# A change to a kernel

A Trainium2 kernel in raw Bass. Each change is traced through the code before it is run; then its result is given, and at the end why.

## The inputs

From the reference program:

~~~python
D_MODEL = 1024
BATCH = 1
SEQ = 512
DEPTH = 2
GRID_W = 64
CTX_LEN = 256
HEAD_DIM = 64
D_MIX = D_MODEL
A_HEADS = D_MIX // (2 * HEAD_DIM)
A_DIM = A_HEADS * HEAD_DIM
B_Q_HEADS = D_MIX // (2 * HEAD_DIM)
B_KV_HEADS = max(1, B_Q_HEADS // 4)
B_Q_DIM = B_Q_HEADS * HEAD_DIM
B_KV_DIM = B_KV_HEADS * HEAD_DIM
C_HEADS = D_MIX // HEAD_DIM
C_DIM = C_HEADS * HEAD_DIM
EVEN_SPLITS = (3 * A_DIM, A_DIM, A_HEADS, A_HEADS, A_HEADS, A_HEADS, B_Q_DIM, B_KV_DIM, B_KV_DIM)
IN_EVEN = sum(EVEN_SPLITS)
IN_ODD = 3 * C_DIM
SHORT_CONV = 3
DELTA_CHUNK = 64
Q_BLOCK = 128
NA_ROWS_MAX = 8
NA_COLS = 16
ROPE_THETA = 10000.0
N_EXPERTS = 16
EXPERT_FF = D_MODEL
EC_CAPACITY = 2
N_EVEN = (DEPTH + 1) // 2
N_ODD = DEPTH // 2
EPS = 1e-6
F32 = jnp.float32
kernel_name = 'hybrid_deltanet_gqa_natten_ecmoe_dit'
~~~

The reference program's inputs, by name, type and shape:

~~~text
x: float32 [1, 512, 1024]
c: float32 [1, 1024]
ctx: float32 [1, 256, 1024]
c_ctx: float32 [1024]
ada_w: float32 [2, 1024, 6144]
ada_b: float32 [2, 6144]
ln1_g: float32 [2, 1024]
ln2_g: float32 [2, 1024]
even_w_in: float32 [1, 1024, 2848]
even_conv_w: float32 [1, 3, 1536]
even_a_log: float32 [1, 2, 8]
even_dt_bias: float32 [1, 2, 8]
even_out_norm_g: float32 [1, 64]
even_q_norm_g: float32 [1, 64]
even_k_norm_g: float32 [1, 64]
even_w_out: float32 [1, 1024, 1024]
odd_w_in: float32 [1, 1024, 3072]
odd_rpb: float32 [1, 16, 15, 31]
odd_w_out: float32 [1, 1024, 1024]
router_w: float32 [2, 1024, 16]
expert_w_gate: float32 [2, 16, 1024, 1024]
expert_w_up: float32 [2, 16, 1024, 1024]
expert_w_down: float32 [2, 16, 1024, 1024]
final_norm_g: float32 [1024]
~~~

## The kernel

This version passes the check below. Parts that the changes do not touch are left out, as marked.

~~~python
from contextlib import ExitStack
import numpy as np
import concourse.bass as bass
from concourse import mybir
from concourse.alu_op_type import AluOpType as ALU
ACT = mybir.ActivationFunctionType
AX = mybir.AxisListType.X
F32 = mybir.dt.float32
P = 128
D = 1024
KT = D // P
CTX, LAT = 256, 512
TOK = CTX + LAT
CT, LT = CTX // P, LAT // P
NT = CT + LT
HD = 64
# ... lines 17 to 98 left out
        self.eng, self.sem, self.count = eng, sem, 0
# ... lines 100 to 109 left out
def bc(ap, shape):
    return ap.broadcast_to(shape)
def build(nc, t, out):
    ctx = ExitStack()
    with ctx:
        def sb(name, words):
            return ctx.enter_context(nc.sbuf_tensor(name + "_sb", [P, words], F32))
        def sem(name):
            return ctx.enter_context(nc.semaphore(name))
        ps = ctx.enter_context(nc.psum_tensor("ps", [P, 8, 512], F32))
        hs = sb("h", NT * D)
        H = hs[:, :].rearrange("p (t d) -> p t d", t=NT)
# ... lines 122 to 134 left out
        AT = scale_t[:, :].rearrange("p (w v k) -> p w v k", w=2, v=2)
        stat_t = sb("stats", 32)
        eps_t = sb("eps", 2)
        EPSC, ONE = eps_t[:, 0:1], eps_t[:, 1:2]
# ... lines 139 to 141 left out
        def region(first, words, pattern=None, **kw):
            assert first + words <= WORK, (first, words, WORK)
            ap = work[:, first:first + words]
            return ap.rearrange(pattern, **kw) if pattern else ap
# ... lines 146 to 153 left out
        def add(kind, *args):
# ... lines 155 to 171 left out
        dve_step, pool_step = sem("dve_step"), sem("pool_step")
# ... lines 173 to 214 left out
        def ada_rows_dve(dve, l, r, bank):
# ... lines 216 to 218 left out
            nc.vector.tensor_tensor(ROWS[:, r, :], ps[:, bank, :], ROWS[:, r, :], ALU.add).then_inc(rows_ok, 1)
# ... lines 220 to 248 left out
        def norm_act(act, n, tiles, junk, ctx_too, w, A, ready):
# ... lines 250 to 258 left out
            nc.scalar.activation(stat_t[:, 8 + tiles[0]:8 + NT], stat_t[:, tiles[0]:NT], ACT.Sqrt,
                                 bias=EPSC, scale=1.0 / D).then_inc(rt_ok, 1)
# ... lines 261 to 264 left out
            for k in range(KT):
                act.wait_ge(tr_ok, KT * runs + k + 1)
                nc.scalar.activation(A[:, k, 0:CTX], ps[:, 2 * (k % 2) + 1, 0:CTX], ACT.Identity,
                                     scale=AT[:, w, 1, k:k + 1], bias=modT[:, 1, 3 * w, k:k + 1]) \
                    .then_inc(ac_ok, 1)
        def norm_dve(dve, n, tiles, xn, w, A, by_column=False):
            runs, tiles0, ctx0 = before(n)
            dve.wait_ge(rt_ok, runs + 1)
            nc.vector.reciprocal(stat_t[:, 16 + tiles[0]:16 + NT], stat_t[:, 8 + tiles[0]:8 + NT]).then_inc(rc_ok, 1)
# ... lines 274 to 281 left out
            for k in range(KT):
# ... lines 283 to 287 left out
                nc.vector.tensor_scalar(dst, src, AT[:, w, 0, k:k + 1], modT[:, 0, 3 * w, k:k + 1],
                                        ALU.mult, ALU.add).then_inc(am_ok, 1)
        def norm_pe(pe, n, tiles, xn, ctx_too):
            runs, tiles0, ctx0 = before(n)
            pe.wait_ge(xn_ok, tiles0 + len(tiles))
            for k in range(KT):
# ... lines 294 to 297 left out
                for tt in tiles:
                    bank, col = (2 * (k % 2) + 1, tt * P) if tt < CT else (2 * (k % 2), (tt - CT) * P)
# ... lines 300 to 310 left out
        ZS = region(11776, NT * 512, "p (t n) -> p t n", t=NT)
# ... lines 312 to 331 left out
        GO = region(30440, 64)
        CW = region(30504, CONV_TILES * 3, "p (c w) -> p c w", w=3)
        YC = H
# ... lines 335 to 391 left out
        def proj_act(act):
            for j in range(NT, 3 * NT):
                tt = j % NT
                projected(act, j // NT, tt)
                if j < 2 * NT:
                    nc.scalar.copy(QKB[:, tt, 0:512], ps[:, j % 4, :]).then_inc(tp_act, 1)
                else:
                    nc.scalar.activation(ZS[:, tt, :], ps[:, j % 4, :], ACT.Silu).then_inc(tp_act, 1)
# ... lines 400 to 409 left out
        def gates_dve(dve, step):
            dve.wait_ge(tp_dve, NT)
            dve.wait_ge(qtp_load, 16 * 7)
            nc.vector.tensor_tensor(v4(LA), AB[:, :, :, 0, :],
                                    bc(DTB.rearrange("p (d h) -> p d h", d=2).unsqueeze(1), [P, NT, 2, 8]),
                                    ALU.add).then_inc(ab_x, 1)
            dve.wait_ge(ab_e, 5)
            step(nc.vector.scalar_tensor_tensor(LA, LA, 0.0, TMPE, ALU.max, ALU.add))
            nc.vector.scalar_tensor_tensor(LA.rearrange("p (t m) -> p t m", t=NT),
                                           LA.rearrange("p (t m) -> p t m", t=NT), -1.0,
                                           bc(ALOG.unsqueeze(1), [P, NT, 16]), ALU.mult, ALU.mult).then_inc(ab_la, 1)
            step(nc.vector.tensor_scalar(v4(TMPG), GB[:, :, :, 1, :], 1.0, None, ALU.add))
            nc.vector.reciprocal(GB[:, :, :, 1, :], v4(TMPG)).then_inc(ab_beta, 1)
# ... lines 423 to 428 left out
        def gates_act(act):
# ... lines 430 to 433 left out
            nc.scalar.activation(TMPE, TMPG, ACT.Exp, scale=-1.0).then_inc(ab_e, 1)
            nc.scalar.activation(ALOG, ALOG, ACT.Exp).then_inc(ab_e, 1)
            nc.scalar.activation(GB[:, :, :, 1, :], AB[:, :, :, 1, :], ACT.Exp, scale=-1.0).then_inc(ab_e, 1)
            act.wait_ge(ab_e, 4)
            nc.scalar.activation(TMPE, TMPE, ACT.Ln, bias=ONE).then_inc(ab_e, 1)
# ... lines 439 to 460 left out
        def bnorm_act(act):
            act.wait_ge(tp_dve, NT)
            act.wait_ge(tp_act, NT)
            for tt in range(NT):
                if tt >= 2:
                    act.wait_ge(bss_ok, tt - 1)
                nc.scalar.activation(SQJ[:, tt % 2, :], QKB[:, tt, :], ACT.Square).then_inc(bsq_ok, 1)
            act.wait_ge(bss_ok, NT)
            nc.scalar.activation(SS[:, 64:124], SS[:, 0:60], ACT.Sqrt, bias=EPSC, scale=1.0 / HD).then_inc(brt_ok, 1)
        def bnorm_dve(dve, step):
            for tt in range(NT):
                dve.wait_ge(bsq_ok, tt + 1)
                nc.vector.tensor_reduce(SS[:, tt * 10:tt * 10 + 10], SQJ[:, tt % 2, :].rearrange(
                    "p (h d) -> p h d", d=HD), AX, ALU.add).then_inc(bss_ok, 1)
# ... lines 475 to 477 left out
            for tt in range(NT):
# ... lines 479 to 495 left out
                nc.vector.tensor_tensor(x2, T[2], T[3], ALU.add).then_inc(bqk_ok, 1)
# ... lines 497 to 514 left out
        def btrans_act(act):
            act.wait_ge(qtp_zero, 1)
            for tt in range(NT):
# ... lines 518 to 520 left out
                nc.scalar.copy(KTB[:, tt * P:(tt + 1) * P], ps[:, 2 * (tt % 2) + 1, 0:P]).then_inc(bqt_act, 1)
# ... lines 522 to 524 left out
        def gqa_pe(pe):
# ... lines 526 to 546 left out
            for n in range(ITEMS):
# ... lines 548 to 554 left out
                for c in range(nk):
                    bank, col = (4 + c // 4, c % 4 * P) if nk > 2 else (4 + c, 0)
# ... lines 557 to 567 left out
        def gqa_dve(dve, step):
# ... lines 569 to 574 left out
            def tile_out(tt):
                dve.wait_ge(gq_exp, 8 * tt + 8)
                nc.vector.reciprocal(RINV[:, 8 * tt:8 * tt + 8], RSUM[:, 8 * tt:8 * tt + 8]).then_inc(gq_rinv, 1)
# ... lines 578 to 584 left out
            for n in range(ITEMS + 1):
                if n < ITEMS:
# ... lines 587 to 589 left out
                    nc.vector.tensor_reduce(NEGM[:, n % 2:n % 2 + 1],
                                            ps[:, 2 * (n % 2):2 * (n % 2) + 2, :].rearrange("p b n -> p (b n)")[:, 0:keys(n)],
                                            AX, ALU.max, negate=True).then_inc(gq_max, 1)
# ... lines 593 to 599 left out
        def gqa_act(act):
            for n in range(ITEMS + 1):
# ... lines 602 to 609 left out
                if n >= 1:
# ... lines 611 to 614 left out
                    if keys(m) > CTX:
                        nc.scalar.copy(PT[:, m % 2, 512:768], ps[:, 5, 0:256]).then_inc(gq_pta, 1)
                    else:
                        nc.scalar.copy(PT[:, m % 2, P:2 * P], ps[:, 5, 0:P]).then_inc(gq_pta, 1)
# ... lines 619 to 624 left out
        def conv_pe(pe):
            def back(c):
# ... lines 627 to 631 left out
                for tt in range(NT):
                    bank, col = (b, (tt - CT) * P) if tt >= CT else (b + 1, tt * P)
# ... lines 634 to 648 left out
        def conv_act(act):
# ... lines 650 to 653 left out
            for c in range(CONV_TILES + 3):
                if c < CONV_TILES:
# ... lines 656 to 658 left out
                    nc.scalar.copy(XS[:, c % 2, 1:1 + CTX], ps[:, 2 * (c % 2) + 1, 0:CTX])
                    nc.scalar.copy(XS[:, c % 2, 2 + CTX:2 + TOK], ps[:, 2 * (c % 2), :]).then_inc(cv_x, 1)
                if 1 <= c <= CONV_TILES:
# ... lines 662 to 665 left out
                    nc.scalar.activation(CC[:, m % 3, 0:CTX], CV[:, m % 2, 0:CTX], ACT.Silu)
                    nc.scalar.activation(CC[:, m % 3, CTX:TOK], CV[:, m % 2, CTX + 1:TOK + 1], ACT.Silu).then_inc(cv_s, 1)
                    if c == CONV_TILES - 1:
                        dnorm_roots_act(act)
                if c >= 3:
                    m = c - 3
                    act.wait_ge(cv_tr, m + 1)
                    nc.scalar.copy(QKVT[:, 0:CT, m * P:(m + 1) * P],
                                   ps[:, 5 + 2 * (m % 2), 0:CTX].rearrange("p (t n) -> p t n", n=P)).then_inc(cv_outa, 1)
                if c == CONV_TILES - 2:
                    dnorm_act(act)
        def conv_dve(dve):
# ... lines 678 to 680 left out
            for g in (0, 1 + CTX, XW - 1):
                last = nc.vector.memset(XS[:, :, g:g + 1], 0.0)
            last.then_inc(cv_zero, 1)
            for c in range(CONV_TILES + 2):
                if c < CONV_TILES:
# ... lines 686 to 690 left out
                    step(nc.vector.scalar_tensor_tensor(y, x[:, 1:n + 1], CW[:, c, 1:2], y, ALU.mult, ALU.add))
                    nc.vector.scalar_tensor_tensor(y, x[:, 2:n + 2], CW[:, c, 2:3], y, ALU.mult, ALU.add).then_inc(cv_c, 1)
                if c >= 2:
                    m = c - 2
                    dve.wait_ge(cv_tr, m + 1)
                    nc.vector.tensor_copy(QKVT[:, CT:NT, m * P:(m + 1) * P],
# ... lines 697 to 699 left out
                elif c == CONV_TILES - 1:
                    dnorm_roots_dve(dve, step)
                    dnorm_scale_dve(dve, 0)
                elif c >= CONV_TILES:
# ... lines 704 to 706 left out
        ORDER = [(0, 0), (1, 1), (1, 0), (0, 1), (2, 0), (5, 1), (3, 0), (4, 1), (4, 0), (3, 1), (5, 0), (2, 1)]
# ... lines 708 to 724 left out
        S = region(30504, 1024, "p (d q n) -> p d q n", d=2, q=4)
        DO = heads(31528, HD)
        ATB = region(5120, 2048, "p (b h n) -> p b h n", b=2, h=8)
        RR, VN = heads(7168, HD), heads(7680, HD)
# ... lines 729 to 734 left out
            return RMS[g % 2]
        def EB(n):
            return EBS[n % 4]
        def attn(i, h):
            if i < FIRST:
# ... lines 740 to 745 stand in the diff
        (dn_e, dn_rb, dn_t, dn_kt, dn_qt, dn_rm, dn_eye, dn_v, dn_wd, dn_lp, dn_la, dn_ld, dn_cp, dn_cd, dn_ktl, dn_ok, dn_ra) = (
            sem("dn_" + n) for n in "e rb t kt qt rm eye v wd lp la ld cp cd ktl ok ra".split())
        GT_, V32_, G64_, VAB_ = range(4)
        def lp(stage, g, t_, d=1):
            return 12 * g + ((t_ + 1, 2 + t_ + 1)[stage] if stage < G64_ else 4 * (stage - 1) + 2 * t_ + d + 1)
        def lv(stage, g, t_):
            return 8 * g + 2 * stage + t_ + 1
        def lv2(stage, t_):
            return 2 * stage + t_ + 1
# ... lines 755 to 776 left out
        def dnorm_act(act):
            act.wait_ge(cv_outd, AK // P)
            act.wait_ge(cv_outa, AK // P)
            for tt in range(NT):
                if tt >= 2:
                    act.wait_ge(head_ss, tt - 1)
                nc.scalar.activation(DJ(tt), QKVT[:, tt, 0:AK].rearrange("p (w n) -> p w n", w=2), ACT.Square).then_inc(head_sq, 1)
        def dnorm_roots_act(act):
            act.wait_ge(head_ss, NT)
            nc.scalar.activation(DSS[:, 1, :], DSS[:, 0, :], ACT.Sqrt, bias=EPSC).then_inc(head_rt, 1)
            nc.scalar.activation(DSILU, EPSC, ACT.Silu)
        def dnorm_sums_dve(dve):
            for tt in range(NT):
                dve.wait_ge(head_sq, tt + 1)
                nc.vector.tensor_reduce(DSS[:, 0, tt * 16:tt * 16 + 16].rearrange("p (w h) -> p w h", w=2),
                                        DJ(tt).rearrange("p w (h d) -> p w h d", d=HD), AX, ALU.add).then_inc(head_ss, 1)
        def dnorm_roots_dve(dve, step):
            dve.wait_ge(head_rt, 1)
            r = DSS[:, 2, :].rearrange("p (t w h) -> p t w h", t=NT, w=2)
            step(nc.vector.reciprocal(DSS[:, 2, :], DSS[:, 1, :]))
            step(nc.vector.tensor_scalar(r[:, :, 0, :], r[:, :, 0, :], HD ** -0.5, None, ALU.mult))
        def dnorm_scale_dve(dve, g):
            dve.wait_ge(cv_outa, AK // P)
            for tt in GROUPS[g]:
                x = QKVT[:, tt, 0:AK].rearrange("p (h d) -> p h d", d=HD)
                nc.vector.tensor_tensor(x, x, bc(DSS[:, 2, tt * 16:tt * 16 + 16].unsqueeze(2), [P, 16, HD]),
# ... lines 803 to 817 left out
        def prep_pe(pe, g):
# ... lines 819 to 822 left out
            elif g == 2:
                pe.wait_ge(dn_ok, FIRST)
            for t_, tt in enumerate(GROUPS[g]):
                if g == 1:
                    pe.wait_ge(dn_rm, muls(0, 2 * t_ + 1))
                for c in range(8):
                    bank = gram_bank(t_, 0) + (1 if c < 4 else 0)
# ... lines 830 to 841 left out
        def levels_pe(pe, g):
# ... lines 843 to 846 left out
            else:
                pe.wait_ge(dn_ok, RUNS[1][1])
# ... lines 849 to 858 left out
            for t_ in range(2):
                n = 2 * g + t_
                pe.wait_ge(dn_la, lv(GT_, g, t_))
                if g == 2:
                    pe.wait_ge(dn_ld, lv2(GT_, t_))
                for d in range(2):
                    s = 2 * t_ + d
                    for h in range(8):
                        o = d * 256 + h * 32
                        for b in range(2):
                            a, c = slice(64 * b, 64 * b + 32), slice(64 * b + 32, 64 * b + 64)
# ... lines 870 to 875 left out
            for t_ in range(2):
                n = 2 * g + t_
                pe.wait_ge(dn_la, lv(V32_, g, t_))
                if g == 2:
                    pe.wait_ge(dn_ld, lv2(V32_, t_))
# ... lines 881 to 889 left out
            for t_ in range(2):
                n = 2 * g + t_
                for d in range(2):
                    s = 2 * t_ + d
                    if g == 2 and d == 1:
                        pe.wait_ge(dn_ld, lv2(G64_, t_))
                    else:
                        pe.wait_ge(dn_la, lv(G64_, g, t_))
# ... lines 898 to 906 left out
        def chunk_first_pe(pe, i):
            tt, d = ORDER[i]
            if i >= 2:
                pe.wait_ge(dn_cd, cd("s", i - 2))
                pe.wait_ge(dn_ok, i - 1)
# ... lines 912 to 917 left out
        def chunks_pe(pe, lo, hi):
# ... lines 919 to 925 left out
            for i in range(lo, hi):
                tt, d = ORDER[i]
# ... lines 928 to 930 left out
                for h in range(8):
                    mm = pe.matmul(ps[:, 4, h * HD:(h + 1) * HD], WX[:, w_slot(tt, d), h, :], RR[:, h, :],
# ... lines 933 to 942 left out
                                   KTL[:, i % 2, 2 * q:2 * q + 2, :].rearrange("p h n -> p (h n)"),
                                   VN[:, 2 * q:2 * q + 2, :].rearrange("p h n -> p (h n)"), start=True, stop=True)
                mm.then_inc(dn_cp, 1)
                pe.wait_ge(dn_back[i % 2], 16 * (i // 2 + 1))
                for h in range(8):
# ... lines 948 to 953 stand in the diff
            levels_pe(pe, 0)
            chunks_pe(pe, *RUNS[0])
            prep_pe(pe, 2)
            levels_pe(pe, 1)
            chunks_pe(pe, *RUNS[1])
            levels_pe(pe, 2)
            chunks_pe(pe, *RUNS[2])
        def decay_act(act, n):
# ... lines 962 to 964 left out
            for h in range(8):
                last = nc.scalar.activation(e[:, h, :], e[:, h, :], ACT.Abs, bias=GB[:, tt, d, 0, h:h + 1], scale=-1.0)
            last.then_inc(dn_e, 1)
            act.wait_ge(dn_e, 2 * n + 1)
            nc.scalar.activation(e, e, ACT.Exp, scale=-1.0).then_inc(dn_e, 1)
        def beta_act(act, n):
            g, (tt, d) = n // 4, PREP[n]
            act.wait_ge(dn_e, 2 * n + 2)
            for h in range(8):
                last = nc.scalar.activation(RM(g)[:, n % 4, h, :], EB(n)[:, h, :], ACT.Copy, scale=GB[:, tt, d, 1, h:h + 1])
            last.then_inc(dn_ra, 1)
        def pack_act(act, g):
            for s in range(4):
                act.wait_ge(dn_rm, 8 * g + s + 1)
                for b in range(4):
                    r = slice(32 * b, 32 * b + 32)
                    last = nc.scalar.copy(packed(s)[r], RM(g)[r, s, :, 32 * b:32 * b + 32])
            last.then_inc(dn_ra, 1)
        def turned_act(act, n):
# ... lines 984 to 986 left out
            nc.scalar.copy(KTR[:, tt].rearrange("p q n -> p (q n)"), ps[:, gram_bank(t_, 0), :]).then_inc(dn_kt, 1)
            nc.scalar.copy(QKVT[:, tt, 0:512], ps[:, gram_bank(t_, 0) + 1, :]).then_inc(dn_qt, 1)
        def pair_psum(rows, bank, d):
            return ps[rows, bank, d * 256:d * 256 + 256].rearrange("p (h n) -> p h n", h=8)
        def diag(v, s):
            return v.rearrange("p (t d h) n -> p d t h n", t=2, d=2)[:, s]
        def levels_act(act, g):
# ... lines 994 to 998 left out
            for b in range(2):
                r = slice(32 * b, 32 * b + 32)
                nc.scalar.copy(t64[r, :, :, 32 * b:32 * b + 32], diag(VLO, 0)[r])
                r = slice(64 + 32 * b, 96 + 32 * b)
                nc.scalar.copy(t64[r, :, :, 32 * b:32 * b + 32], diag(VUP, 1)[r])
            if g < 2:
                act.wait_ge(dn_spill[3], 16 * (g + 2))
            for t_ in range(2):
                act.wait_ge(dn_lp, lp(GT_, g, t_))
                if g < 2:
                    nc.scalar.activation(GT[96:128, t_, :], ps[96:128, LBANK[t_][1], :], ACT.Copy, scale=-1.0)
                nc.scalar.activation(GT[32:64, t_, :], ps[32:64, LBANK[t_][0], :], ACT.Copy, scale=-1.0).then_inc(dn_la, 1)
            act.wait_ge(dn_zero, g // 2 + 1)
            for t_ in range(2):
                act.wait_ge(dn_lp, lp(V32_, g, t_))
                if g < 2:
                    nc.scalar.copy(w[64:96, 0, t_, :, 96:128], pair_psum(slice(64, 96), LBANK[t_][1], 0))
                    nc.scalar.copy(t64[64:96, t_, :, 32:64], pair_psum(slice(64, 96), LBANK[t_][1], 1))
                    nc.scalar.copy(w[96:128, 1, t_, :, 64:96], pair_psum(slice(96, 128), LBANK[t_][1], 1))
# ... lines 1018 to 1029 stand in the diff
                if g < 2:
                    act.wait_ge(dn_lp, lp(VAB_, g, t_, 1))
                    last = nc.scalar.copy(w[64:128, 1, t_, :, 0:64],
                                          ps[64:128, LBANK[t_][1], :].rearrange("p (h n) -> p h n", h=8))
                last.then_inc(dn_la, 1)
        def dn_act(act):
# ... lines 1036 to 1049 left out
            for n in range(8, 12):
                if n == 8:
                    act.wait_ge(dn_lp, lp(G64_, 0, 1, 1))
                decay_act(act, n)
                beta_act(act, n)
            turned_act(act, 4)
            turned_act(act, 5)
# ... lines 1057 to 1062 stand in the diff
                if s % 2 == 0:
                    dve.wait_ge(dn_t, 4 * g + s // 2 + 3)
                if g == 0:
                    dve.wait_ge(dn_rb, n + 1)
                else:
                    dve.wait_ge(dn_ra, 5 * g - 4 + s + 1)
# ... lines 1069 to 1071 left out
            for s in range(4):
                n = 4 * g + s
                d = PREP[n][1]
                step.mark(nc.vector.tensor_tensor(EB(n), EB(n), bc(AMASK[:, d, :].unsqueeze(1), [P, 8, P]), ALU.mult))
# ... lines 1076 to 1079 left out
        class Inverse:
# ... lines 1081 to 1086 left out
            def steps(self, count):
                for j in range(self.done, min(self.done + count, 31)):
                    k = 31 - j
                    o = OUTER[:, 0:k * (j + 1)].rearrange("p (i c) -> p i c", i=k)
                    self.step(nc.vector.tensor_tensor(o, bc(NB[:, j + 1:32, j:j + 1], [P, k, j + 1]),
                                                      bc(WB[:, j:j + 1, 0:j + 1], [P, k, j + 1]), ALU.mult))
# ... lines 1093 to 1103 left out
        def levels_dve(dve, stage):
            g, t64 = 2, T64S[2]
            w = WX[:, w_slots(g):w_slots(g) + 4].rearrange("p (t d) h n -> p d t h n", d=2)
            if stage == V32_:
                dve.wait_ge(dn_zero, g // 2 + 1)
            for t_ in range(2):
                dve.wait_ge(dn_lp, lp(stage, g, t_))
                if stage == GT_:
                    nc.vector.tensor_scalar(GT[96:128, t_, :], ps[96:128, LBANK[t_][1], :], -1.0, None, ALU.mult) \
                        .then_inc(dn_ld, 1)
                elif stage == V32_:
                    nc.vector.tensor_copy(w[64:96, 0, t_, :, 96:128], pair_psum(slice(64, 96), LBANK[t_][1], 0))
                    nc.vector.tensor_copy(t64[64:96, t_, :, 32:64], pair_psum(slice(64, 96), LBANK[t_][1], 1))
                    nc.vector.tensor_copy(w[96:128, 1, t_, :, 64:96], pair_psum(slice(96, 128), LBANK[t_][1], 1)) \
                        .then_inc(dn_ld, 1)
                elif stage == G64_:
# ... lines 1120 to 1124 left out
        def col(v):
            return bc(v.unsqueeze(2), [P, 8, HD])
        def chunk_rest_dve(dve, i, step):
            tt, d = ORDER[i]
            v = QKVT[:, tt, AK:AK + 512].rearrange("p (h n) -> p h n", h=8)
            dve.wait_ge(dn_cp, cp("ks", i))
            step(nc.vector.tensor_tensor(RR, ps[:, i % 2, :].rearrange("p (h n) -> p h n", h=8), col(v4(EG)[:, tt, d, :]),
                                         ALU.mult))
            last = nc.vector.tensor_tensor(RR, v, RR, ALU.subtract)
            if d == 1:
                step(last)
                last = nc.vector.tensor_tensor(RR, RR, col(GB[:, tt, d, 1, :]), ALU.mult)
            last.then_inc(dn_cd, 1)
        def chunk_new_dve(dve, i, step):
            tt, d = ORDER[i]
            dve.wait_ge(dn_cp, cp("x", i))
            x = ps[:, 4, :].rearrange("p (h n) -> p h n", h=8)
            if d == 0:
                nc.vector.tensor_tensor(VN, x, col(GB[:, tt, d, 1, :]), ALU.mult).then_inc(dn_cd, 1)
# ... lines 1144 to 1147 left out
            step(nc.vector.tensor_tensor(s8, s8, col(v4(EGL)[:, tt, d, :]), ALU.mult))
        def chunk_end_dve(dve, i, step):
            tt, d = ORDER[i]
            dve.wait_ge(dn_cp, cp("sm", i))
            for par in range(2):
                r = slice(64 * par, 64 * par + 64)
                last = nc.vector.tensor_tensor(S[r, d, :, r], S[r, d, :, r],
                                               ps[r, 5, :].rearrange("p (q n) -> p q n", q=4)[:, :, r], ALU.add)
            last.then_inc(dn_cd, 1)
            step(nc.vector.tensor_tensor(DO, ps[:, 2 + i % 2, :].rearrange("p (h n) -> p h n", h=8),
                                         col(v4(EG)[:, tt, d, :]), ALU.mult))
            dve.wait_ge(dn_cp, cp("av", i))
            o = YC[:, tt, 0:512]
            flat = DO.rearrange("p h n -> p (h n)")
            if tt not in [a for a, _ in ORDER[:i]]:
                nc.vector.tensor_tensor(o, ps[:, 6 + i % 2, :], flat, ALU.add).then_inc(dn_ok, 1)
            else:
                step(nc.vector.tensor_tensor(flat, ps[:, 6 + i % 2, :], flat, ALU.add))
                nc.vector.tensor_tensor(o, flat, o, ALU.add).then_inc(dn_ok, 1)
        def chunks_dve(dve, run, step, inverse, between):
            lo, hi = RUNS[run]
            dve.wait_ge(dn_la, lv(VAB_, run, 1))
            chunk_rest_dve(dve, lo, step)
            for i in range(lo, hi):
                inverse.steps(between)
                chunk_new_dve(dve, i, step)
# ... lines 1174 to 1180 stand in the diff
            inverse.end()
            for g in range(2):
                prep_dve(dve, g + 1, step)
                inverse = Inverse(dve, g + 1, step)
                levels_zero_dve(dve, g)
                inverse.steps(24 if g == 0 else 27)
                chunks_dve(dve, g, step, inverse, 1)
                inverse.end()
# ... lines 1189 to 1194 stand in the diff
                pool.wait_ge(dn_v, 3 * g - 1)
            nc.gpsimd.memset(WB.rearrange("p i c -> p (i c)"), 0.0).then_inc(dn_eye, 1)
            pool.wait_ge(dn_eye, 2 * g + 1)
            flat = WB.rearrange("p i c -> p (i c)")
            first = flat[:, 0:32]
            nc.gpsimd.memset(bass.AP(first.tensor, first.offset, [first.ap[0], [33, 32]]), 1.0).then_inc(dn_eye, 1)
        def beta_pool(pool, n):
            tt, d = PREP[n]
            pool.wait_ge(dn_e, 2 * n + 2)
            nc.gpsimd.tensor_tensor(RM(0)[:, n], EB(n), bc(GB[:, tt, d, 1, :].unsqueeze(2), [P, 8, P]), ALU.mult) \
                .then_inc(dn_rb, 1)
        def levels_pool(pool, g):
# ... lines 1207 to 1210 left out
            for b in range(4):
                r = slice(32 * b, 32 * b + 32)
# ... lines 1213 to 1215 left out
        def keys_pool(pool, i):
            tt, d = ORDER[i]
# ... lines 1218 to 1225 left out
            nc.gpsimd.tensor_tensor(KTL[:, i % 2], k, col(v4(EK)[:, tt, d, :]), ALU.mult).then_inc(dn_ktl, 1)
        def zero_pool(first):
            nc.gpsimd.memset(ring_t[:, first * 1024:(first + 4) * 1024], 0.0).then_inc(dn_zero, 1)
        def dn_pool(pool):
# ... lines 1230 to 1244 left out
            pool.wait_ge(dn_lp, lp(G64_, 1, 1, 1))
# ... lines 1246 to 1249 left out
        def dn_sync(sp):
# ... lines 1251 to 1254 left out
            def decay(n):
                tt, d = PREP[n]
                if n == 11:
                    sp.wait_ge(dn_lp, lp(V32_, 0, 1))
# ... lines 1259 to 1270 left out
            def back(i):
# ... lines 1272 to 1276 left out
                sp.dma_start(to, attn_rows[PREP.index(ORDER[i])].rearrange("p (t n) -> p t n", t=2)) \
# ... lines 1278 to 1283 left out
            spill_group(1)
            sp.wait_ge(dn_la, lv(VAB_, 0, 1))
            for i in range(FIRST):
                back(i)
            spill_group(2)
# ... lines 1289 to 1341 stand in the diff
                if j >= 4:
                    pe.wait_ge(ok_sem, base + j - 3)
                c = ycols(tt)
                for k in range(KT):
                    w = landed(pe, u0 + k)
# ... lines 1347 to 1352 left out
        def outproj_dve(dve, u0, tiles, mm_sem, prod_sem, ok_sem, w, PROD, base=0):
            n = 2 * len(tiles)
            for j in range(n + 1):
                if j < n:
# ... lines 1357 to 1361 left out
                    v = 1 if tt < CT else 0
                    nc.vector.tensor_tensor(PROD[:, j % 4, :], ps[:, 4 + j % 4, :], GATE[:, w, v, half * 512:half * 512 + 512],
                                            ALU.mult).then_inc(ok_sem, 1)
                if j >= 1:
# ... lines 1366 to 1368 left out
                    nc.vector.tensor_tensor(hh, hh, PROD[:, (j - 1) % 4, :], ALU.add).then_inc(prod_sem, 1)
# ... lines 1370 to 1392 left out
        AFFC = region(30040, CT * 48, "p (t e) -> p t e", t=CT)
        ROWS0 = region(29128, LAT)
        C0 = 32
        LT4 = region(13312, TOK, "p (t n) -> p t n", t=NT)
# ... lines 1397 to 1402 left out
        def tiles_of(l):
            return range(NT) if l == 0 else range(CT, NT)
        def logits_pe(pe, l, half):
            if half == 0:
                pe.wait_ge(mo["wr"], 16 * (l + 1))
            spans = [(4, LO, LAT)] + ([(5, 0, CTX)] if l == 0 else [])
            for bank, first, n in spans:
                for j in range(4):
# ... lines 1411 to 1413 left out
                    mm = pe.matmul(ps[32 * j:32 * j + 32, bank, 0:n], w, AM[:, k, first:first + n],
# ... lines 1415 to 1417 left out
        def pick_pe(pe, l):
# ... lines 1419 to 1423 left out
            for i, tt in enumerate(tiles_of(l)):
# ... lines 1425 to 1441 left out
        def pick_act(act, l):
            t0 = tiles_of(l)[0]
            if l == 0:
                act.wait_ge(mo["lg"], 1)
                nc.scalar.copy(LT4[:, 0:CT, :].rearrange("p t n -> p (t n)"), ps[:, 5, 0:CTX]).then_inc(lg_ctx, 1)
# ... lines 1447 to 1457 left out
        def pick_dve(dve, l, step):
# ... lines 1459 to 1461 left out
            nc.vector.tensor_copy(LT4[:, CT:NT, :].rearrange("p t n -> p (t n)"), ps[:, 4, 0:LAT]).then_inc(lg_lat, 1)
# ... lines 1463 to 1519 left out
            nc.vector.tensor_scalar(TOKH[0:CAP_L, :], ps[0:CAP_L, 4, 0:NE], float(-CTX), None, ALU.add).then_inc(mo["sg"], 1)
        def rows_sync(sp, l):
            for n, i in enumerate(tiles_of(l)):
                sp.wait_ge(op_x, OP0 * l + 2 * n + 2)
# ... lines 1524 to 1615 left out
        def moe_act(act, l, u0):
            def tokens(p):
                if l == 0:
                    act.wait_ge(mp["x_mm"], turned(l, p) + 1)
                    for k in range(KT):
                        last = nc.scalar.activation(XSC[:, k, :], ps[:, 4, k * 64:(k + 1) * 64], ACT.Identity,
                                                    scale=AT[:, 1, 1, k:k + 1], bias=modT[:, 1, 3, k:k + 1])
# ... lines 1623 to 1636 left out
            act.dma_start(H[:, CT:NT, :], hl_rows.rearrange("(t p) d -> p t d", p=P)).then_inc(mp["back"], 16)
            if l == 0:
                act.wait_ge(mp["addc"], 32 * NPAIR)
                act.dma_start(H[:, 0:CT, :], hc_rows.rearrange("(t p) d -> p t d", p=P)).then_inc(mp["back"], 16)
# ... lines 1641 to 1675 left out
        def moe_pool(pool, l):
# ... lines 1677 to 1682 left out
            if l == 0:
                pool.wait_ge(op_x, 1)
# ... lines 1685 to 1693 left out
            for p in range(NPAIR):
# ... lines 1695 to 1698 left out
                for e in range(2):
# ... lines 1700 to 1703 left out
                    if l == 0:
                        r = slice(2 * CAP_C * e, 2 * CAP_C * e + 2 * CAP_C)
                        pool.wait_ge(mp["yc"], p + 1) if e == 0 else pool.wait_ge(mp["addc"], 32 * p + 16)
                        pool.indirect_dma_start(hc_rows.rearrange("t (n d) -> (t n) d", n=2),
                                                at(TOKX[0:2 * CAP_C, 2 * p + e:2 * p + e + 1]), YC0[r], None,
                                                compute_op=ALU.add).then_inc(mp["addc"], 16)
# ... lines 1710 to 1715 left out
        def first_rows(sp, l, more):
            if more:
                sp.wait_ge(op_x, OP0 * l + 1)
# ... lines 1719 to 1800 left out
        def oproj_act(act):
# ... lines 1802 to 1808 left out
            for m in range(7):
# ... lines 1810 to 1813 left out
                nc.scalar.copy(VO[:, m, 512:1024], ps[:, 2 * (m % 2) + 1, :]).then_inc(o_ac, 1)
# ... lines 1815 to 1871 left out
        def oatt_dve(dve, step):
            def heads_out(g):
                dve.wait_ge(gq_exp, GB0 + 8 * g + 8)
                nc.vector.reciprocal(OINV[:, 8 * g:8 * g + 8], OSUM[:, 8 * g:8 * g + 8]).then_inc(gq_rinv, 1)
# ... lines 1876 to 1879 left out
                nc.vector.tensor_tensor(OB[:, g % 2, :].rearrange("p (h d) -> p h d", d=HD),
                                        ps[:, 5 + g % 2, :].rearrange("p (h d) -> p h d", d=HD),
                                        bc(OINV[:, 8 * g:8 * g + 8].unsqueeze(2), [P, 8, HD]), ALU.mult).then_inc(gq_o, 1)
# ... lines 1883 to 1910 left out
        def oatt_act(act):
            act.wait_ge(w_free, U_OV + KT)
            for n in range(OITEMS + 1):
# ... lines 1914 to 1919 left out
                if n >= 1:
# ... lines 1921 to 1924 left out
                    nc.scalar.copy(OPT[:, m % 2, :], ps[:, 3 + m % 2, :]).then_inc(gq_pta, 1)
        def odd_pe(pe):
# ... lines 1927 to 1932 left out
            def ycols(tt):
                pe.wait_ge(o_yc, OITEMS // 8 + tt - CT + 1)
                return lambda k: YR[:, k, (tt - CT) * P:(tt - CT + 1) * P]
            outproj_pe(pe, U_OUT1, list(range(CT, NT)), ycols, op_mm, op_ok, OP0)
        def odd_dve(dve, step):
# ... lines 1938 to 1946 left out
            dve.wait_ge(op_x, OP0 + 2 * LT)
# ... lines 1948 to 1953 left out
        def odd_pool(pool):
# ... lines 1955 to 1958 left out
            for q in range(OITEMS // 4):
# ... lines 1960 to 1963 left out
                pool.dma_start(BIAS[:, q % 4], t["bias"][kind, :, 4 * (q % 4):4 * (q % 4) + 4, :]).then_inc(o_bias[q % 4], 16)
        FIN = region(0, LT * D, "p (t d) -> p t d", t=LT)
        def final_act(act):
# ... lines 1967 to 1973 left out
            nc.scalar.activation(stat_t[:, 8:8 + LT], stat_t[:, 0:LT], ACT.Sqrt, bias=EPSC, scale=1.0 / D).then_inc(rt_ok, 1)
        def final_dve(dve):
            dve.wait_ge(rt_ok, 5)
            dve.wait_ge(fin_in, 16)
            nc.vector.reciprocal(stat_t[:, 16:16 + LT], stat_t[:, 8:8 + LT]).then_inc(rc_ok, 1)
# ... lines 1979 to 1983 left out
        def stream_units(sp, lo, hi):
            for u in range(lo, hi):
# ... lines 1986 to 1989 left out
                if kind == "ada":
                    l, n = args
                    sp.dma_start(slot, ada_unit(l, n)[0]).then_inc(sig, 16)
                    if (l, n) == (0, 4):
                        sp.dma_start(H[:, 0:CT, :], t["ctx"].rearrange("(t p) d -> p t d", p=P)).then_inc(x_in, 16)
                        sp.dma_start(H[:, CT:NT, :], t["x"].rearrange("(t p) d -> p t d", p=P)).then_inc(x_in, 16)
                    if (l, n) == (0, 4):
# ... lines 1997 to 2000 left out
                        sp.dma_start(GAIN[:, 0:512].rearrange("p (h d) -> p h d", d=HD),
                                     t["gq"].partition_broadcast(P).unsqueeze(1).broadcast_to([P, 8, HD])).then_inc(qtp_load, 16)
                        sp.dma_start(GAIN[:, 512:640].rearrange("p (h d) -> p h d", d=HD),
                                     t["gk"].partition_broadcast(P).unsqueeze(1).broadcast_to([P, 2, HD])).then_inc(qtp_load, 16)
                        sp.dma_start(ROPE, t["rope"].rearrange("p (t w c) -> p t w c", t=LT, w=2)).then_inc(qtp_load, 16)
                        sp.dma_start(CW, t["cw"].rearrange("p (c w) -> p c w", w=3)).then_inc(qtp_load, 16)
                elif kind == "blk":
# ... lines 2008 to 2010 left out
                elif kind == "conv":
                    sp.dma_start(slot, t["wconv"][args[0]]).then_inc(sig, 16)
                elif kind in ("wout0", "wout1", "wv"):
# ... lines 2014 to 2037 left out
        def _(pe):
# ... lines 2039 to 2061 left out
            pe.wait_ge(yt_ok, KT)
            pe.wait_ge(yt_oka, KT)
            outproj_pe(pe, U_OUT0, list(range(NT)), lambda tt: lambda k: YT[:, k, tt * P:(tt + 1) * P], op_mm, op_ok)
# ... lines 2065 to 2068 left out
            norm_pe(pe, "n2_1", range(CT, NT), XM, False)
# ... lines 2070 to 2072 left out
        def _(dve):
            step = Chain(dve, dve_step)
            nc.vector.memset(EPSC, EPS)
            nc.vector.memset(ONE, 1.0).then_inc(dve_eps, 1)
            nc.vector.memset(A[:, :, CTX:LO], 0.0)
# ... lines 2078 to 2080 left out
            ada_finish_dve(dve, 0, step)
            norm_dve(dve, "n1_0", range(NT), XN, 0, A)
            proj_dve(dve)
            gates_dve(dve, step)
            bnorm_dve(dve, step)
            btrans_dve(dve)
# ... lines 2087 to 2093 stand in the diff
            dve.wait_ge(op_x, 2 * NT)
            norm_dve(dve, "n2_0", range(NT), XM, 1, AM)
            pick_dve(dve, 0, step)
            moe_dve(dve, 0, U_MOE[0])
            odd_dve(dve, step)
            norm_dve(dve, "n2_1", range(CT, NT), XM, 1, AM)
# ... lines 2100 to 2103 left out
        def _(act):
# ... lines 2105 to 2111 left out
            proj_act(act)
            gates_act(act)
            bnorm_act(act)
            ada_finish_act(act, 0)
            btrans_act(act)
# ... lines 2117 to 2123 stand in the diff
            pick_act(act, 0)
            moe_act(act, 0, U_MOE[0])
            odd_act(act)
            norm_act(act, "n2_1", range(CT, NT), MJ, False, 1, AM,
                     lambda act, i: act.wait_ge(op_x, OP0 + 2 * i + 2))
# ... lines 2129 to 2132 left out
        def _(pool):
# ... lines 2134 to 2143 left out
            pool.wait_ge(yt_tr, KT)
            pool.dma_start(H[:, 0:CT, :], t["ctx"].rearrange("(t p) d -> p t d", p=P)).then_inc(h_back, 16)
            pool.dma_start(H[:, CT:NT, :], t["x"].rearrange("(t p) d -> p t d", p=P)).then_inc(h_back, 16)
# ... lines 2147 to 2151 left out
            pool.wait_ge(op_mm, OP0)
# ... lines 2153 to 2165 left out
~~~

## The check

Each version is built for the chip and then run in the instruction-level simulator with its race detector on. The run must end, and the outputs must be finite and agree with the reference within bounds. A version can fail by a data race, a semaphore race, a deadlock, NaN or inf, wrong values, a read of memory that it has not written, or a refusal by the build. The simulator fills memory that was never written with NaN and refuses most reads of bytes that still belong to an earlier tile. The race detector takes semaphore waits and drains, with what follows from them, as order. Queue order serves between TensorE's matmuls and transposes, except in the row-tile case below; on another engine it does not order a compute instruction's write after an earlier compute instruction's read, whatever the distance. It also counts as data races, when nothing orders them, two engines on one PSUM bank and 32-partition quadrant, reads included; two matmuls from different row tiles of one tiling mode into one bank and quadrant; and two Pool instructions in which different Q7 cores both read or both write the same 16 partitions, the cores being counted from each operand's start partition. A wait on an engine's compute instruction covers its earlier compute instructions. Most reads of SBUF or PSUM bytes last written under another tensor's name are refused, padding included.

## Change 1, to the kernel above

~~~diff
--- before.py
+++ after.py
@@ -740,6 +740,7 @@
                 return H[:, 2 + 2 * (i % 2) + h // 4, h % 4 * P:(h % 4 + 1) * P]
             return ATB[:, i % 2, h, :]
         head_sq, head_ss, head_rt = (sem("head_" + n) for n in "sq ss rt".split())
+        og_ok = sem("og_ok")
         dn_qk, dn_zero, dn_masks, dn_step = (sem("dn_" + n) for n in "qk zero masks step".split())
         dn_grow, dn_spill = ([sem(f"dn_{n}{b}") for b in range(4)] for n in ("grow", "spill"))
         dn_back = [sem(f"dn_back{b}") for b in range(2)]
@@ -948,6 +949,32 @@
                     mm = pe.matmul(ps[:, 6 + i % 2, h * HD:(h + 1) * HD], attn(i, h), VN[:, h, :],
                                    start=True, stop=True)
                 mm.then_inc(dn_cp, 1)
+        GATED = [1, 0, 4, 3, 5, 2]
+        GATED_AT = [2, 3, 8, 9, 10, 11]
+        OJ = region(9216, 1024, "p (b n) -> p b n", b=2)
+        OSS = region(30116, 3 * 48, "p (w n) -> p w n", w=3)
+        def gate_square_act(act, j):
+            act.wait_ge(dn_ok, GATED_AT[j] + 1)
+            if j >= 2:
+                act.wait_ge(head_ss, NT + j - 1)
+            nc.scalar.activation(OJ[:, j % 2, :], YC[:, GATED[j], 0:512], ACT.Square).then_inc(head_sq, 1)
+        def gate_root_act(act, j):
+            c = slice(8 * GATED[j], 8 * GATED[j] + 8)
+            act.wait_ge(head_ss, NT + j + 1)
+            nc.scalar.activation(OSS[:, 1, c], OSS[:, 0, c], ACT.Sqrt, bias=EPSC, scale=1.0 / HD).then_inc(head_rt, 1)
+        def gate_sum_dve(dve, j):
+            c = slice(8 * GATED[j], 8 * GATED[j] + 8)
+            dve.wait_ge(head_sq, NT + j + 1)
+            nc.vector.tensor_reduce(OSS[:, 0, c], OJ[:, j % 2, :].rearrange("p (h d) -> p h d", d=HD), AX, ALU.add) \
+                .then_inc(head_ss, 1)
+        def gate_dve(dve, j, step):
+            tt = GATED[j]
+            c = slice(8 * tt, 8 * tt + 8)
+            dve.wait_ge(head_rt, 1 + j + 1)
+            step(nc.vector.reciprocal(OSS[:, 2, c], OSS[:, 1, c]))
+            o = YC[:, tt, 0:512].rearrange("p (h d) -> p h d", d=HD)
+            step(nc.vector.tensor_tensor(o, o, bc(OSS[:, 2, c].unsqueeze(2), [P, 8, HD]), ALU.mult))
+            nc.vector.tensor_tensor(YC[:, tt, 0:512], YC[:, tt, 0:512], ZS[:, tt, :], ALU.mult).then_inc(og_ok, 1)
         def dn_pe(pe):
             prep_pe(pe, 0)
             prep_pe(pe, 1)
@@ -1018,12 +1045,18 @@
                 nc.scalar.copy(w[0:32, 0, t_, :, 32:64], pair_psum(slice(0, 32), LBANK[t_][0], 0))
                 nc.scalar.copy(t64[32:64, t_, :, 0:32], pair_psum(slice(32, 64), LBANK[t_][0], 0))
                 nc.scalar.copy(w[32:64, 1, t_, :, 0:32], pair_psum(slice(32, 64), LBANK[t_][0], 1)).then_inc(dn_la, 1)
+            if g == 2:
+                gate_square_act(act, 0)
+                gate_square_act(act, 1)
             for t_ in range(2):
                 for d in range(2 if g < 2 else 1):
                     act.wait_ge(dn_lp, lp(G64_, g, t_, d))
                     last = nc.scalar.activation(g64(g, 2 * t_ + d)[64:128].rearrange("p h n -> p (h n)"),
                                                 ps[64:128, LBANK[t_][d], :], ACT.Copy, scale=-1.0)
                 last.then_inc(dn_la, 1)
+            if g == 2:
+                gate_root_act(act, 0)
+                gate_root_act(act, 1)
             for t_ in range(2):
                 act.wait_ge(dn_lp, lp(VAB_, g, t_, 0))
                 last = nc.scalar.copy(w[0:64, 0, t_, :, 64:128], ps[0:64, LBANK[t_][0], :].rearrange("p (h n) -> p h n", h=8))
@@ -1057,6 +1090,9 @@
             pack_act(act, 2)
             levels_act(act, 1)
             levels_act(act, 2)
+            for j in range(2, NT):
+                gate_square_act(act, j)
+                gate_root_act(act, j)
         def prep_dve(dve, g, step):
             for s in range(4):
                 n = 4 * g + s
@@ -1174,7 +1210,15 @@
                 if i + 1 < hi:
                     chunk_rest_dve(dve, i + 1, step)
                 inverse.steps(between)
+                if i >= 10:
+                    gate_dve(dve, i - 8, step)
+                if i >= 9:
+                    gate_sum_dve(dve, i - 7)
                 chunk_end_dve(dve, i, step)
+            if run == 2:
+                gate_dve(dve, 4, step)
+                gate_sum_dve(dve, 5)
+                gate_dve(dve, 5, step)
         def dn_dve(dve, step):
             prep_dve(dve, 0, step)
             inverse = Inverse(dve, 0, step)
@@ -1189,6 +1233,15 @@
             levels_zero_dve(dve, 2)
             for stage in range(4):
                 levels_dve(dve, stage)
+                if stage == GT_:
+                    zs = ZS.rearrange("p t (h d) -> p (t h) d", d=HD)
+                    step(nc.vector.tensor_tensor(zs, zs, bc(GO.unsqueeze(1), [P, NT * 8, HD]), ALU.mult))
+                elif stage == V32_:
+                    gate_sum_dve(dve, 0)
+                    gate_sum_dve(dve, 1)
+                elif stage == G64_:
+                    gate_dve(dve, 0, step)
+                    gate_dve(dve, 1, step)
             chunks_dve(dve, 2, step, inverse, 0)
         def eye_pool(pool, g):
             if g > 0:
@@ -1289,53 +1342,31 @@
             for i in range(FIRST, 12):
                 back(i)
             sp.wait_ge(dn_cp, cp("x", 11))
-        og_ok, yt_tr, yt_ok, yt_oka, h_back, op_mm, op_ok, op_x = (sem(n) for n in (
-            "og_ok", "yt_tr", "yt_ok", "yt_oka", "h_back", "op_mm", "op_ok", "op_x"))
-        OJ = region(6400, 1024, "p (b n) -> p b n", b=2)
-        OSS = region(7424, 3 * 48, "p (w n) -> p w n", w=3)
+        yt_tr, yt_ok, yt_oka, h_back, op_mm, op_ok, op_x = (sem(n) for n in (
+            "yt_tr", "yt_ok", "yt_oka", "h_back", "op_mm", "op_ok", "op_x"))
+        YT_ORDER = [4, 5, 6, 7, 0, 1, 2, 3]
         YT = region(0, KT * TOK, "p (k t) -> p k t", k=KT)
         PROD = region(16200, 4 * 512, "p (b n) -> p b n", b=4)
-        def gated_act(act):
-            for tt in range(NT):
-                if tt == 0:
-                    act.wait_ge(dn_ok, len(ORDER))
-                if tt >= 2:
-                    act.wait_ge(head_ss, NT + tt - 1)
-                nc.scalar.activation(OJ[:, tt % 2, :], YC[:, tt, 0:512], ACT.Square).then_inc(head_sq, 1)
-            act.wait_ge(head_ss, 2 * NT)
-            nc.scalar.activation(OSS[:, 1, :], OSS[:, 0, :], ACT.Sqrt, bias=EPSC, scale=1.0 / HD).then_inc(head_rt, 1)
-        def gated_dve(dve, step):
-            for tt in range(NT):
-                dve.wait_ge(head_sq, NT + tt + 1)
-                nc.vector.tensor_reduce(OSS[:, 0, tt * 8:tt * 8 + 8], OJ[:, tt % 2, :].rearrange("p (h d) -> p h d", d=HD),
-                                        AX, ALU.add).then_inc(head_ss, 1)
-            dve.wait_ge(head_rt, 2)
-            step(nc.vector.reciprocal(OSS[:, 2, :], OSS[:, 1, :]))
-            zs = ZS.rearrange("p t (h d) -> p (t h) d", d=HD)
-            step(nc.vector.tensor_tensor(zs, zs, bc(GO.unsqueeze(1), [P, NT * 8, HD]), ALU.mult))
-            for tt in range(NT):
-                o = YC[:, tt, 0:512].rearrange("p (h d) -> p h d", d=HD)
-                step(nc.vector.tensor_tensor(o, o, bc(OSS[:, 2, tt * 8:tt * 8 + 8].unsqueeze(2), [P, 8, HD]), ALU.mult))
-                nc.vector.tensor_tensor(YC[:, tt, 0:512], YC[:, tt, 0:512], ZS[:, tt, :], ALU.mult).then_inc(og_ok, 1)
         def yt_pe(pe):
-            pe.wait_ge(og_ok, NT)
-            for k in range(KT):
-                if k >= 2:
-                    pe.wait_ge(yt_ok, k - 1)
-                    pe.wait_ge(yt_oka, k - 1)
+            pe.wait_ge(dn_ok, len(ORDER))
+            for n, k in enumerate(YT_ORDER):
+                if k == 0:
+                    pe.wait_ge(og_ok, NT)
+                if n >= 2:
+                    pe.wait_ge(yt_ok, n - 1)
+                    pe.wait_ge(yt_oka, n - 1)
                 for tt in range(NT):
-                    bank, col = (2 * (k % 2) + 1, tt * P) if tt < CT else (2 * (k % 2), (tt - CT) * P)
+                    bank, col = (2 * (n % 2) + 1, tt * P) if tt < CT else (2 * (n % 2), (tt - CT) * P)
                     tr = pe.transpose(ps[:, bank, col:col + P], YC[:, tt, k * P:(k + 1) * P], IDENT)
                 tr.then_inc(yt_tr, 1)
         def yt_dve(dve):
-            for k in range(KT):
-                dve.wait_ge(yt_tr, k + 1)
-                nc.vector.tensor_copy(YT[:, k, CTX:TOK], ps[:, 2 * (k % 2), :]).then_inc(yt_ok, 1)
+            for n, k in enumerate(YT_ORDER):
+                dve.wait_ge(yt_tr, n + 1)
+                nc.vector.tensor_copy(YT[:, k, CTX:TOK], ps[:, 2 * (n % 2), :]).then_inc(yt_ok, 1)
         def yt_act(act):
-            act.wait_ge(og_ok, NT)
-            for k in range(KT):
-                act.wait_ge(yt_tr, k + 1)
-                nc.scalar.copy(YT[:, k, 0:CTX], ps[:, 2 * (k % 2) + 1, 0:CTX]).then_inc(yt_oka, 1)
+            for n, k in enumerate(YT_ORDER):
+                act.wait_ge(yt_tr, n + 1)
+                nc.scalar.copy(YT[:, k, 0:CTX], ps[:, 2 * (n % 2) + 1, 0:CTX]).then_inc(yt_oka, 1)
         def outproj_pe(pe, u0, tiles, ycols, mm_sem, ok_sem, base=0):
             for j in range(2 * len(tiles)):
                 tt, half = tiles[j // 2], j % 2
@@ -2087,7 +2118,6 @@
             gqa_dve(dve, step)
             conv_dve(dve)
             dn_dve(dve, step)
-            gated_dve(dve, step)
             yt_dve(dve)
             dve.wait_ge(h_back, 32)
             outproj_dve(dve, U_OUT0, list(range(NT)), op_mm, op_x, op_ok, 0, PROD)
@@ -2117,7 +2147,6 @@
             gqa_act(act)
             conv_act(act)
             dn_act(act)
-            gated_act(act)
             yt_act(act)
             norm_act(act, "n2_0", range(NT), MJ, True, 1, AM,
                      lambda act, i: act.wait_ge(op_x, 2 * i + 2))
~~~

### Trace

1. The hunks, in order.
 - `og_ok` is created earlier.
 - New helpers `gate_square_act`, `gate_root_act`, `gate_sum_dve` and `gate_dve` work on `OJ` (work words 9216..10240) and `OSS` (30116..30260). They use `head_sq`, `head_ss`, `head_rt` and `og_ok`.
 - `levels_act` gets squares 0 and 1 after the V32 copies and roots 0 and 1 after the G64 copies, at g == 2.
 - `dn_act` ends with squares and roots 2..5.
 - `chunks_dve` gets gates and sums at i >= 9, plus a tail for run 2.
 - `dn_dve` multiplies `ZS` by `GO` after stage GT, then runs sums 0, 1 and gates 0, 1.
 - The old gated functions and their calls go. `yt_*` uses `YT_ORDER`, banks by n, and waits on `dn_ok` first and `og_ok` at k == 0.

2. Do `GATED` and `GATED_AT` name finished tiles? In `ORDER`, the second visits are tile 1 at i=2, tile 0 at 3, tile 4 at 8, tile 3 at 9, tile 5 at 10 and tile 2 at 11. This matches [1,0,4,3,5,2] and [2,3,8,9,10,11]. `chunk_end_dve` raises `dn_ok` once per i, so `GATED_AT[j] + 1` is exactly the count after the second sum. No later chunk touches a gated tile. Each tile is gated once, so `og_ok` reaches 6 = NT.

3. Do the semaphore counts line up? The dnorm phase leaves `head_sq` = 6, `head_ss` = 6 and `head_rt` = 1. Square j brings `head_sq` to 7+j, and the sum waits for NT+j+1 = 7+j. Sum j brings `head_ss` to 7+j, and the root waits for 7+j. Root j brings `head_rt` to 2+j, and the gate waits for 1+j+1. Squares, sums and roots each run in j order 0..5 on one engine. No wait can be met by another increment.

4. Is there a cycle in the level phase? DVE after V32 waits in sum 0 for square 0. ACT issues that after its own V32 copies, needing `dn_ok` 3, and square 1 needs 4; both come from earlier runs. ACT's V32 copies need PE results that depend on GT work, which DVE did one stage earlier. ACT's G64 copies wait for `lp(G64_, 2, t_, 0)`. PE makes these after the V32 copies of both engines, which DVE has already issued before the sums. Root 0 needs sum 0. DVE after its G64 copies waits in gate 0 for root 0, and ACT reaches root 0 without VAB. PE's later wait on `dn_ld` for G64 is met before gate 0. This closes without a cycle.

5. Is there a cycle in run 2? Each `gate_sum_dve(i - 7)` must find its square allowed.
 - i=9: sum 2 needs square 2, hence `dn_ok` 9, raised by end(8).
 - i=10: gate 2 needs root 2, which needs sum 2, done. Sum 3 needs `dn_ok` 10, raised by end(9).
 - i=11: gate 3 and sum 4 need `dn_ok` 11, from end(10).
 - Tail: gate 4 needs `head_rt` 6, from root 4 after sum 4. Sum 5 needs `dn_ok` 12, from end(11). Then gate 5 follows.

 ACT's queue, square then root per j, matches. Its roots wait only for sums already placed ahead of the DVE gate. PE waits for `dn_ok` and `dn_cd`, and neither sits behind a PE result that is missing.

6. Are the in-place operations ordered? The Trainium skill's page on VectorE says a same-engine read after write needs a semaphore. For `YC`, the DVE write raises `dn_ok`, ACT waits and squares, and root j raises `head_rt`; `gate_dve` waits for that before reading and overwriting. That chain also covers ACT's read, because a wait covers earlier instructions. Reciprocal and multiply go through `step`, the last multiply raises `og_ok`. `OSS[:, 0, c]` and `OSS[:, 1, c]` are written before their readers through `head_ss` and `head_rt`. Each `OSS` slice is disjoint by tile.

7. `OJ` has two slots. Square 2 waits for `head_ss` 7, which is sum 0; square 5 waits for 10, which is sum 3. Both the reader and the earlier writer of the slot are covered.

8. Does the new place of `OJ` overwrite live data? Printed neighbours are `ATB` 5120..7168, `RR` 7168 and `VN` 7680..8192, with `ZS` from 11776. The owner of 9216..10240 is in left-out lines. Its first write comes after `lp(V32_, 2, 1)`, so PE has finished the GT and V32 products, and the inverse work that feeds them. Buffers of those stages are free if nothing reads them later; a chunk buffer there would not be. `OSS` ends at 30260, below `GO` at 30440, `CW` and `S` at 30504. Its previous owner is also unprinted. Nothing shown overlaps live data.

9. Is `ZS` ready at stage GT? ACT wrote it in `proj_act`, and DVE has since waited on later ACT increments such as `dn_la`. `GO` was loaded for the old code's same read, and `S` begins above it. The multiply is stepped before gate 0 reads `ZS`. It runs once.

10. `yt_pe` now starts at `dn_ok` 12 instead of `og_ok` 6. Columns 512..1023 for k=4..7 are not touched by the gates, which use 0..511. The last DVE reads of banks 2, 3, 5, 6 and 7 precede `dn_ok` 12. The gates use no PSUM, so the bank collisions described by the Trainium skill's page on PSUM find no second party in banks 0..3. For n=2 the wait is 1 on each of `yt_ok` and `yt_oka`, freeing banks 0 and 1; at n=7 it is 6. k=0 occurs at n=4 and waits for all six gates, covering k=1..3.

11. Does ACT lose protection with its old `og_ok` wait removed? It writes `YT` (0..6144) only after `yt_tr`. PE's `attn` reads in `ATB` come before that, and `dn_ok` 12 covers DVE's work. The late gates touch `OJ`, `OSS`, `ZS` and `YC`, all outside `YT`. The refill of `H` waits for `yt_tr` 8, after PE's `og_ok` wait, so DVE and ACT accesses to `YC` are done. `PROD` (16200 on) starts above the end of `ZS` at 14848.

12. Operands are legal: SBUF only, fp32, on ACT and DVE, and `og_ok` exists before use. The riskiest access is the first square into `OJ` at 9216. The wait on `lp(V32_, 2, 1)` orders it behind the GT and V32 products, though the former owner is unprinted. The order and counts all close, so the forecast is a pass, with the remaining doubt in those two relocated regions.

Verdict before the run: it passes the check (chance of passing: 80 in 100).

### Result

The version passed the check. It also gave the right result on a Trainium2 chip.

## Why change 1 passed

A near version failed with a data race:

~~~text
PsumBankConflict: PSUM bank conflict (core 0): PE WRITE(ps) and the earlier DVE READ(ps) both use PSUM bank 3, partitions 0-31, and nothing orders them: the earlier instruction is DVE instruction #668 and engine PE is only synchronized with DVE instructions through #660.
Prior Instruction I-11853 : DVE TensorTensor out=[dt.float32@work_sb_set+31528:[[32161, 128], [1, 512]]] in=[dt.float32@ps_set+1536:[[4096, 128], [1, 512]], dt.float32@work_sb_set+15560:[[32161, 128], [1, 8], [0, 64]]] op=AluOpType.mult  update:S[dve_step]++1
[cut]
~~~

From that version to this one:

~~~diff
--- before.py
+++ after.py
@@ -1349,4 +1349,5 @@
         PROD = region(16200, 4 * 512, "p (b n) -> p b n", b=4)
         def yt_pe(pe):
+            pe.wait_ge(dn_ok, len(ORDER))
             for n, k in enumerate(YT_ORDER):
                 if k == 0:
~~~

The most exposed place is the start of `yt_pe`. It opens with k=4..7, which need no gate, so `pe.wait_ge(og_ok, NT)` comes only at k == 0, the fifth trip. The first two trips have no `yt_ok` wait either. Trip n=1 writes bank `2 * (n % 2) + 1` = 3 for tiles 0 and 1, and bank 2 for the others.

In the last chunk, `chunk_end_dve` reads `ps[:, 2 + i % 2, :]` with i=11, which is bank 3, and writes `DO`. The near version's message shows this read: its input offset 1536 is 3 × 512, its output offset 31528 is `DO`, and it updates `dve_step`. It is DVE #668, while PE was synchronized only through #660.

The differing line, `pe.wait_ge(dn_ok, len(ORDER))`, waits for 12. DVE raises `dn_ok` to 12 in the same `chunk_end_dve(11)`, after that read and after the reads of banks 5 and 7, and a wait covers an engine's earlier instructions. The removed code had the order through `og_ok`, raised by gates that followed all chunks.

The rule comes from the stated check and the message: two engines on one bank and 32-partition quadrant need an order. The Trainium skill's PSUM page describes the same collision as a hardware error. The near version was not run on a chip.

The trace in hindsight. The trace reached the real cause in step 10: "The last DVE reads of banks 2, 3, 5, 6 and 7 precede `dn_ok` 12." Step 12 nevertheless named the first square into `OJ` as the riskiest access, where the near run points to bank 3.

One detail is false, without effect on the verdict: step 5 says that at i=11 gate 3 needs `dn_ok` 11. Gate 3 needs root 3, which needs sum 3 and square 3, hence `dn_ok` 10; ACT issues root 3 before square 4. Only sum 4 needs `dn_ok` 11. 

Step 8 rested on left-out lines: the earlier owners of work words 9216..10240 and 30116..30260 are not printed, and "Buffers of those stages are free" was a guess. Step 9 took the load of `GO` from the old read. The pass settles these doubts for the simulator's check, as far as races and values go; the correct chip output agrees, but does not prove the order.

To carry over. When a transpose stage is started before the wait that used to guard all of it, list the PSUM banks of its first trips against the previous stage's last reads on other engines, and find the wait whose increment follows those reads.
